# A change to a kernel

A Trainium2 kernel in raw Bass. Each change is traced through the code before it is run; then its result is given, and at the end why.

## The inputs

From the reference program:

~~~python
D_MODEL = 1024
BATCH = 1
SEQ = 512
DEPTH = 2
N_A_LAYERS = DEPTH // 2
N_B_LAYERS = DEPTH - N_A_LAYERS
CONV_WIDTH = 31
N_HEADS = 16
HEAD_DIM = D_MODEL // N_HEADS
D_FF = 4 * D_MODEL
D_PLE = 256
Q_BLOCK = 128
EPS = 1e-6
NEG_BIG = -1e30
DEPTH_2 = 1
LRU_WIDTH = 512
LRU_HEADS = 8
LRU_HEAD_DIM = LRU_WIDTH // LRU_HEADS
LRU_CONV = 4
LRU_C = 8.0
MOBA_HEADS = 8
MOBA_HEAD_DIM = 64
MOBA_WIDTH = MOBA_HEADS * MOBA_HEAD_DIM
MOBA_BLOCK = 256
MOBA_TOPK = 3
MOBA_Q_CHUNK = 16
MEM_LEN = 256
XATTN_HEADS = 4
XATTN_HEAD_DIM = 128
XATTN_WIDTH = XATTN_HEADS * XATTN_HEAD_DIM
N_BRANCH = 3
IN_COLS = 2 * LRU_WIDTH + 3 * MOBA_WIDTH + XATTN_WIDTH + N_BRANCH * D_MODEL
D_FF_2 = 3 * D_MODEL
FFN_CONV = 3
NORM_EPS = 1e-6
_drawn_inputs = setup_inputs
def setup_inputs(seed=0):
    out = dict(first_inputs(seed))
    for name, value in second_inputs(seed + 1).items():
        if name != "x":
            out[name + "_2"] = value
    return out
def setup_inputs(seed=0):
    import zlib
    import numpy as np
    out = dict(_drawn_inputs(seed))
    spreads = {}
    factors = {'mix_norm': 2.74,
     'conv_b_pw1': 5.219,
     'conv_b_dw': 2.767,
     'conv_ln_b': 5.596,
     'kv_norm': 4.45,
     'ple_norm': 8.0,
     'mix_norm_gain_2': 3.655,
     'lru_b_a_2': 29.157,
     'lru_b_x_2': 8.0,
     'mem_norm_gain_2': 8.0,
     'ffn_norm_gain_2': 10.471,
     'ffn_conv_b_2': 29.439,
     'final_norm_gain_2': 22.872,
     'lru_conv_b_2': 3.156}
    for name, (base, spread) in spreads.items():
        noise = np.random.default_rng([zlib.crc32(name.encode()), seed]).standard_normal(out[name].shape)
        drawn = base * np.exp(spread * noise) if base else spread * noise
        out[name] = __import__('jax').numpy.asarray(drawn.astype(out[name].dtype))
    for name, factor in factors.items():
        out[name] = (out[name] * factor).astype(out[name].dtype)
    return out
~~~

## The kernel

This version passes the check below. Parts that the changes do not touch are left out, as marked.

~~~python
from contextlib import ExitStack
import concourse.bass as bass
from concourse import mybir
F32 = mybir.dt.float32
F32R = mybir.dt.float32r
BF16 = mybir.dt.bfloat16
ALU = mybir.AluOpType
ACT = mybir.ActivationFunctionType
AX = mybir.AxisListType
P = 128
S = 512
D = 1024
# ... lines 13 to 72 left out
def build(nc, hbm, out):
# ... lines 74 to 135 left out
    with ExitStack() as ctx:
# ... lines 137 to 492 left out
        def _(pe):
# ... lines 494 to 710 left out
            def head_attention(at, n, queries, keys, values, before):
                t0, N = at["step"], 4 * n
# ... lines 713 to 746 left out
                for i in range(N + 4):
                    if i < N:
                        S_(i)
                    if 3 <= i < N + 3:
# ... lines 751 to 765 left out
            def memory_attention():
                at, N = xat, 16
# ... lines 768 to 793 left out
                for i in range(N + 4):
                    if i < N:
                        S_(i)
                    if i in (1, N):
                        slab_ws(Pos(gxg["slab"] + i // N), Pos(gxg["blk"] + i // N), A)
                    if 3 <= i < N + 3:
# ... lines 800 to 890 left out
        def _(act):
# ... lines 892 to 1146 left out
            def head_attention(at, X, k0, n):
                t0, N = at["step"], 4 * n
# ... lines 1149 to 1163 left out
                for i in range(N + 3):
                    for s in (2 * i, 2 * i + 1):
                        if i >= 3:
                            C_(s - 6)
                        if i < N:
# ... lines 1169 to 1186 left out
            def memory_attention():
                at, N = xat, 16
# ... lines 1189 to 1202 left out
                for i in range(N + 3):
                    if i >= 3:
                        C_(i - 3)
                    if i < N:
# ... lines 1207 to 1331 left out
        def _(v):
# ... lines 1333 to 1555 left out
            v.wait_ge(rstd_done, gate[0]["norm"] + 1)
            for k in range(8):
                bp = Pos(gq["blk"])
                wait_blk(v, bp, k)
                b = bp.slot(4, k)
                stt(qT[:, k], gp[:, b], 0.125, rstd[:], ALU.mult, ALU.mult).then_inc(evac[b], 1)
                for n in range(2 * k - 2, min(2 * k, 8)):
                    if n >= 0:
                        low_h(kvsplit, n, A, "kv")
                if k == 5:
                    v.wait_ge(wf_hi_done, 1)
                    tt(wf_parts[:, :, 32:48], wf[:], f32(wf_parts[:, :, 0:16]), ALU.subtract).then_inc(wf_split, 1)
            def v_blocks(at, dst, n):
                for s in range(n):
                    for t in range(QB):
                        bp = Pos(at["blk"] + 4 * s)
                        wait_blk(v, bp, t)
                        b = bp.slot(4, t)
                        v.tensor_scalar(dst[:, t, HALF * s:HALF * s + HALF], gp[:, b], rcol[:, t:t + 1], None,
                                        ALU.mult).then_inc(evac[b], 1)
            R = slice(0, 16)
            f_, ax, e, z, z2, pl = T[R, 0], T[R, 1], T[R, 2], T[R, 3], U[R, 0], U[R, 1]
            chain = [0]
            def link(ins):
                chain[0] += 1
                ins.then_inc(f_chain, 1)
                v.wait_ge(f_chain, chain[0])
            def log1p_z(e, z, z2, rd, lk):
                lk(v.tensor_scalar(z2, e, 2.0, None, ALU.add))
                lk(v.reciprocal(rd, z2))
                lk(tt(z, e, rd, ALU.mult))
                lk(tt(z2, z, z, ALU.mult))
            def log1p_series(z, z2, pl, lk):
                lk(v.tensor_scalar(pl, z2, ATANH[-1], None, ALU.mult))
                for cf in ATANH[-2::-1]:
                    lk(stt(pl, pl, cf, z2, ALU.add, ALU.mult))
                lk(stt(pl, pl, 1.0, z, ALU.add, ALU.mult))
            for k in range(8):
                scaled(kT[:, k], Pos(gk["blk"]), k)
                if k == 0:
                    v.wait_ge(f_stat, 1)
                    link(tt(f_, ms[R, 2], rstd[R], ALU.mult))
                    link(tt(z2, ms[32:48, 2], rstd[32:48], ALU.mult))
                    link(tt(f_, f_, z2, ALU.add))
                    v.tensor_scalar(f_, f_, par[R, COL["b_f"]:COL["b_f"] + 1], None, ALU.add).then_inc(f_v, 1)
                    v.wait_ge(f_v, 1)
                    stt(ax, f_, -1.0, f_, ALU.mult, ALU.max).then_inc(f_v, 1)
                if k == 1:
                    v.wait_ge(f_exp, 1)
                    log1p_z(e, z, z2, ax, link)
                if k == 3:
                    log1p_series(z, z2, pl, link)
                if k == 5:
                    link(v.tensor_scalar(f_, f_, 0.0, None, ALU.min))
                    link(stt(pl, pl, 2.0, f_, ALU.mult, ALU.subtract))
                    link(v.memset(z2, 1.0))
                    v.tensor_tensor_scan(z, z2, pl, 0.0, ALU.mult, ALU.add).then_inc(f_v, 1)
            v.wait_ge(col_done, 1)
            v_blocks(gv, v_s, 2)
            def head_attention(at, X, k0, n, bias_of, ready):
                t0, N = at["step"], 4 * n
                def B_(s):
                    j, qb, hh = s // 8, ROW_TILE[s // 2 % 4], s % 2
                    w = (qb + 1) * P
                    if s % 8 < 2:
                        ready(2 * j + hh)
                    v.wait_ge(scored, t0 + s + 1)
                    if s >= 8:
                        v.wait_ge(transposed, t0 + s - 7)
                    v.sem_inc(step_open, 1)
                    v.tensor_tensor_reduce(prob_of[2 * qb + hh][:, 0:w], (ms, gp)[s // 2 % 2][:, hh, 0:w], bias_of(2 * j + hh, qb, w), -1.0, 3e38,
                                           ALU.add, ALU.min, nmax[:, s % 8:s % 8 + 1]).then_inc(biased, 1)
                def R_(i):
                    r, qb = 2 * i % 8, ROW_TILE[i % 4]
                    v.wait_ge(exped, t0 + 2 * i + 2)
                    v.reciprocal(rinv[:, r:r + 2], rsum[:, r:r + 2]).then_inc(sum_inv, 2)
                    v.wait_ge(sum_inv, t0 + 2 * i + 2)
                    for hh in range(2):
                        p = prob_of[2 * qb + hh][:, 0:(qb + 1) * P]
                        v.tensor_scalar(p, p, rinv[:, r + hh:r + hh + 1], None, ALU.mult).then_inc(weighted, 1)
# ... lines 1636 to 1649 stand in the diff
            for k in range(9):
                if k < 8:
                    add_h(Pos(wo["blk"]), k)
                if k >= 1:
                    prep(wo, k - 1, B, "ffn1")
            chain_sp = [0]
            def link_sp(ins):
                chain_sp[0] += 1
                ins.then_inc(sp_chain, 1)
                v.wait_ge(sp_chain, chain_sp[0])
            lam = par[:, COL["lam"]:COL["lam"] + 4]
            link_sp(stt(sp[:, 0], lam, -1.0, lam, ALU.mult, ALU.max))
            v.wait_ge(sp_e, 1)
            log1p_z(sp[:, 1], sp[:, 2], sp[:, 3], sp[:, 5], link_sp)
            log1p_series(sp[:, 2], sp[:, 3], sp[:, 4], link_sp)
            link_sp(v.tensor_scalar(sp[:, 6], lam, -1.0, 0.0, ALU.mult, ALU.max))
            link_sp(stt(sp[:, 6], sp[:, 4], 2.0, sp[:, 6], ALU.mult, ALU.add))
            link_sp(v.tensor_scalar(sp[:, 7], sp[:, 6], 4.0, None, ALU.mult))
            assert chain_sp[0] == SP_OPS
            ffn_layer(1, B, A)
            def link_fin(ins, n):
                ins.then_inc(fin_chain, 1)
                v.wait_ge(fin_chain, n)
            v.wait_ge(col_stat, 2)
            link_fin(v.tensor_scalar(colv[:], ms[:, 1, 0:QB], EPS, None, ALU.add), 1)
            link_fin(v.reciprocal(colv[:], colv[:]), 2)
            link_fin(tt(colv2[:], ms[:, 1, QB:2 * QB], colv[:], ALU.mult), 3)
            link_fin(v.tensor_scalar(colv2[:], colv2[:], EPS, None, ALU.add), 4)
            link_fin(v.reciprocal(colv2[:], colv2[:]), 5)
            tt(colv2[:], colv2[:], colv[:], ALU.mult).then_inc(col_var, 1)
            diagonal(2, fin_diag)
            diagonal(3, var_diag)
            v.wait_ge(row_done, 3)
            v.tensor_copy(rstd[:], ms[:, 0]).then_inc(fin_rows, 1)
            v.wait_ge(fin_rows, 1)
            for k in range(4):
                bp = Pos(gqx["blk"])
                wait_blk(v, bp, k)
                stt(qx[:, k], gp[:, bp.slot(4, k)], float(P) ** -0.5, rstd[:], ALU.mult, ALU.mult).then_inc(evac[bp.slot(4, k)], 1)
            v.wait_ge(row_done, 4)
            v.tensor_copy(var[:], ms[:, 2]).then_inc(fin_rows, 1)
            def memory_attention():
                at, N = xat, 16
                t0 = at["step"]
                def M_(i):
                    v.wait_ge(scored, t0 + i + 1)
                    v.tensor_reduce(nmax[:, i % 4:i % 4 + 1], ms[:, i % 2, 0:MEM], AX.X, ALU.max, negate=True).then_inc(biased, 1)
                def R_(i):
                    r = i % 4
                    v.wait_ge(exped, t0 + i + 1)
                    v.reciprocal(rinv[:, r:r + 1], rsum[:, r:r + 1]).then_inc(sum_inv, 1)
                    v.wait_ge(sum_inv, t0 + i + 1)
                    p = prob[:, r, 0:MEM]
                    v.tensor_scalar(p, p, rinv[:, r:r + 1], None, ALU.mult).then_inc(weighted, 1)
# ... lines 1704 to 1716 stand in the diff
                at = br[n]
                for half in range(2):
                    bp = Pos(at["blk"] + 8 * half)
                    if n != 2 and half:
                        v.wait_ge(gm_done, at["gm"] + 4)
                    for c in range(4):
                        scaled(T[:, c], bp, c)
                    for c in range(4):
                        v.wait_ge(sg_done, at["sg"] + 4 * half + c + 1)
                        wait_blk(v, bp, 4 + c)
                        b, m = bp.slot(4, 4 + c), merged[:, 4 * half + c]
                        if n == 2:
                            tt(m, gp[:, b], T[:, c], ALU.mult).then_inc(evac[b], 1)
                        else:
                            tt(T[:, c], gp[:, b], T[:, c], ALU.mult).then_inc(evac[b], 1)
                            wait_evac(v, bp, 4 + c)
                            tt(m, m, T[:, c], ALU.add).then_inc(gm_done, 1)
                        if n == 1 and half:
                            low(mrg["split"], c, a_lo[:, c], merged[:, c], a_hi[:, c])
            v.wait_ge(pad_zero, 2)
            for j in range(4):
                scaled(xap[:, j, 3:], Pos(gxg["blk"]), j)
            for j in range(4):
                scaled(ga[:, j], Pos(gxg["blk"] + 4), j)
                for t in range(4):
                    src = xap[:, j, t:t + S]
                    if t == 0:
                        wait_evac(v, Pos(gxg["blk"]), j)
                        m = v.tensor_scalar(xc[:, j], src, col("lru_w", j), col("lru_b", j), ALU.mult, ALU.add)
                    else:
                        v.wait_ge(xa_c, 4 * j + t)
                        m = stt(xc[:, j], src, col("lru_w", 4 * t + j), xc[:, j], ALU.mult, ALU.add)
                    m.then_inc(xa_c, 1)
            lch = [0]
            def link_l(ins):
                lch[0] += 1
                ins.then_inc(l_chain, 1)
                v.wait_ge(l_chain, lch[0])
            def lru_move(j):
                for hh in range(2):
                    v.wait_ge(l_gate, 2 * j + hh + 1)
                    v.tensor_copy(km[64 * hh:64 * hh + 64, 1], ms[64 - 64 * hh:128 - 64 * hh, hh]).then_inc(l_moved, 1)
            def lru_root(j):
                v.wait_ge(l_act, 5 * j + 4)
                if j:
                    v.wait_ge(lo_done, lru["split"] + j)
                link_l(v.tensor_scalar(U[:, 0], km[:, 3], 1.0, None, ALU.add))
                link_l(v.reciprocal(U[:, 0], U[:, 0]))
                link_l(v.tensor_scalar(km[:, 2], U[:, 0], 2.0, -1.0, ALU.mult, ALU.add))
            def lru_input(j):
                v.wait_ge(l_act, 5 * j + 5)
                link_l(tt(ms[:, 3], ms[:, 3], U[:, 0], ALU.mult))
                link_l(stt(ms[:, 3], ms[:, 3], 2.0, km[:, 1], ALU.mult, ALU.mult))
                link_l(tt(ms[:, 3], ms[:, 3], xc[:, j], ALU.mult))
            def lru_scan(j):
                link_l(v.tensor_tensor_scan(ms[:, 2], km[:, 2], ms[:, 3], 0.0, ALU.mult, ALU.add))
                v.wait_ge(gelu_done, j + 1)
                tt(ms[:, 3], ms[:, 2], ga[:, j], ALU.mult).then_inc(l_y, 1)
            def lru_low(j):
                low(lru["split"], j, b_lo[:, j], ms[:, 3], b_hi[:, j])
            def gate_in(half, c):
                scaled(T[:, c], Pos(br[2]["blk"] + 8 * half), c)
            def gate_out(half, c):
                bp = Pos(br[2]["blk"] + 8 * half)
                v.wait_ge(sg_done, br[2]["sg"] + 4 * half + c + 1)
                wait_blk(v, bp, 4 + c)
                b = bp.slot(4, 4 + c)
                tt(merged[:, 4 * half + c], gp[:, b], T[:, c], ALU.mult).then_inc(evac[b], 1)
            for half in range(2):
                gate_in(half, 0)
                gate_in(half, 1)
                lru_move(2 * half)
                lru_root(2 * half)
                gate_in(half, 2)
                lru_input(2 * half)
                gate_in(half, 3)
                lru_scan(2 * half)
                gate_out(half, 0)
                lru_low(2 * half)
                gate_out(half, 1)
# ... lines 1797 to 1987 left out
~~~

## The check

Each version is built for the chip and then run in the instruction-level simulator with its race detector on. The run must end, and the outputs must be finite and agree with the reference within bounds. A version can fail by a data race, a semaphore race, a deadlock, NaN or inf, wrong values, a read of memory that it has not written, or a refusal by the build. The simulator fills memory that was never written with NaN and refuses most reads of bytes that still belong to an earlier tile. The race detector takes semaphore waits and drains, with what follows from them, as order. Queue order serves between TensorE's matmuls and transposes, except in the row-tile case below; on another engine it does not order a compute instruction's write after an earlier compute instruction's read, whatever the distance. It also counts as data races, when nothing orders them, two engines on one PSUM bank and 32-partition quadrant, reads included; two matmuls from different row tiles of one tiling mode into one bank and quadrant; and two Pool instructions in which different Q7 cores both read or both write the same 16 partitions, the cores being counted from each operand's start partition. A wait on an engine's compute instruction covers its earlier compute instructions. Most reads of SBUF or PSUM bytes last written under another tensor's name are refused, padding included.

## Change 1, to the kernel above

~~~diff
--- before.py
+++ after.py
@@ -1636,14 +1636,14 @@
                 def L_(j):
                     v.wait_ge(hi_done, at["split"] + j + 1)
                     tt(X[1][:, k0 + j], gp[:, 2 + j % 2], f32(X[0][:, k0 + j]), ALU.subtract).then_inc(lo_done, 1)
-                for i in range(N + 1):
+                for i in range(N + 2):
                     if i < N:
                         B_(2 * i)
                         B_(2 * i + 1)
-                    if i:
+                    if i >= 9 and i % 4 == 1:
+                        L_((i - 9) // 4)
+                    if 1 <= i <= N:
                         R_(i - 1)
-                    if i >= 8 and i % 4 == 0:
-                        L_(i // 4 - 2)
                 L_(n - 1)
             head_attention(fox, A, 0, 8, lambda r, qb, w: fbias[:, r % 4, 0:w],
                            lambda r: v.wait_ge(bias_ready[r % 4], 16 * (r // 4 + 1)))
@@ -1704,13 +1704,13 @@
                 def L_(j):
                     v.wait_ge(hi_done, at["split"] + j + 1)
                     tt(b_lo[:, 4 + j], gp[:, 2 + j % 2], f32(b_hi[:, 4 + j]), ALU.subtract).then_inc(lo_done, 1)
-                for i in range(N + 1):
+                for i in range(N + 2):
                     if i < N:
                         M_(i)
-                    if i:
+                    if i >= 9 and i % 4 == 1:
+                        L_((i - 9) // 4)
+                    if 1 <= i <= N:
                         R_(i - 1)
-                    if i >= 8 and i % 4 == 0:
-                        L_(i // 4 - 2)
                 L_(3)
             memory_attention()
             def branch(n, last=False):
~~~

### Trace

1. Hunks, in order.
 - Hunk 1, Vector `head_attention`: the loop grows from `range(N + 1)` to `range(N + 2)`. `L_` moves from trips 8, 12, … (after `R_`) to trips 9, 13, … (between `B_` and `R_`), and `R_` is now guarded by `1 <= i <= N`. It touches the reads of PSUM `gp[:, 2 + j % 2]` and of `X[0]`, the write of `X[1][:, k0 + j]`, the wait on `hi_done` and the increment of `lo_done`, relative to `biased`, `sum_inv` and `weighted`.
 - Hunk 2, Vector `memory_attention`: the same move, with N = 16, `b_lo[:, 4 + j]`, `b_hi[:, 4 + j]` and `gp[:, 2 + j % 2]`.

2. Indices of hunk 1 for the printed call, n = 8, N = 32.
 - Before, i = 8, 12, …, 32 gave `L_(0)` to `L_(6)`, with `L_(7)` after the loop.
 - After, i = 9 gives (9-9)//4 = 0, i = 13 gives 1, i = 17 gives 2, and i = 33 gives 6. `L_(7)` follows.
 - Each j appears once, in ascending order, so `lo_done` has the same count. For n = 4 the trips are 9, 13 and 17, for j = 0, 1, 2, then `L_(3)`.

3. Indices of `R_`.
 - Before, `if i:` over 1..32 gave `R_(0)` to `R_(31)`. After, `1 <= i <= N` gives the same set.
 - At i = 33, `B_` is blocked by `i < N` and `R_` by `i <= N`, so only `L_(6)` is issued. `exped` and `sum_inv` are never asked for a step beyond the last.

4. The resulting Vector order, for general j.
 - Old: B pair 4j+8, R 4j+7, L_j, B pair 4j+9, R 4j+8.
 - New: B pair 4j+8, R 4j+7, B pair 4j+9, L_j, R 4j+8.
 - The only exchange is `L_(j)` with the two `B_` instructions of trip 4j+9.
 - For j = 0 these are s = 18 and 19. For j = 3 (i = 21) they are s = 42 and 43.
 - For j = 6 trip 33 has no `B_`. The old order was R_31, L_6, L_7, and the new order is the same.

5. Can `L_(j)` now wait for a `hi_done` that never comes?
 - The line is `v.wait_ge(hi_done, at["split"] + j + 1)`.
 - In the old order that value had to be reachable with B through 4j+8 and R through 4j+7 done. In the new order B through 4j+9 and R through 4j+7 are done.
 - The Vector engine has offered a superset of the old progress, so nothing that `hi_done` needs from it has been withheld. The Scalar lines that raise it are left out, but this argument does not need their position.

6. Can the moved-ahead `B_` wait for something that needs `L_(j)`?
 - For j = 0, `B_(18)` waits `scored >= t0 + 19` and, since s >= 8, `transposed >= t0 + 11`. `B_(19)` needs 20 and 12.
 - The TensorE loop issues `S_(i)` first in each trip, and a second group under `3 <= i < N + 3`, which is i-3. The range to N + 4 leaves room for a group at i-4. The bodies of these groups are left out.
 - `S_(9)` is at TensorE trip 9. Transposes up to count 12 are steps 0..11, which are pairs 0..5, and pair 5 falls in trip 8.
 - Bank 2 holds the output of j = 0, and its next owner is j = 2, whose first probabilities are pair 8. Those must be weighted by `R_(8)`, which the Vector engine issues after `L_(0)` in both orders.
 - So the natural rewrite of bank 2 lies behind `R_(8)`, at TensorE trip 11 or 12, after `S_(9)`. The output of j = 1, at pairs 4 to 7, is in bank 3 and has no earlier owner in this call.

7. The same question in the middle, j = 3, trip 21.
 - `B_(42)` waits `scored` 43 and `transposed` 35. `B_(43)` waits 44 and 36, which is pairs 0..17.
 - The output of j = 4 (pairs 16..19, bank 2) replaces j = 2, whose `L_(2)` was issued at trip 17.
 - `L_(3)` protects bank 3 against j = 5, which starts at pair 20. Its `weighted` comes from `R_(20)`, issued after `L_(3)` in trip 21. No cycle appears. The exact `lo_done` wait on TensorE is left out.

8. Does anything lose an order it had only implicitly?
 - A `weighted` wait covers earlier Vector instructions. `R_(4j+8)` still follows `L_(j)`, so a TensorE wait on its `weighted` increments covers the bank read as before.
 - A `biased` wait for s = 8j+18 or 8j+19 used to cover `L_(j)` and no longer does. The users of those counts are the exponentials of pair 4j+9 and the rewrite of its score slot.
 - That score slot is `(ms, gp)[s // 2 % 2][:, hh]`, hence bank 0 or 1 of either tensor, and `L_` reads `gp` bank 2 or 3. The rewrite of bank 2 + j % 2 needs pair 4j+8 weighted, which closes through `R_`.

9. Bank conflicts.
 - The Trainium skill's page on PSUM says that two engines on one bank and quadrant raise an error, reads included.
 - `L_(j)` reads `gp[:, 2 + j % 2]` after the `hi_done` wait, so the Scalar read of that bank is over. The next TensorE write there is the one in steps 6 and 8. With `L_` later by two instructions, both bounds stand.

10. Vector hazards among neighbours.
 - `B_` writes `prob_of[...]` and `nmax`. `L_` writes `X[1][:, k0 + j]`. `R_` writes `rinv` and the probabilities.
 - `L_` shares no bytes with either neighbour, so the exchange leaves no write unordered against a read on this engine.
 - `nmax[:, s % 8]` and `rinv` keep their relative order, since B and R are not exchanged with each other.

11. `ready` in the moved `B_`.
 - It runs when `s % 8 < 2`. In trip 4j+9, s % 8 is 2 or 3, so no `bias_ready` wait moved ahead of `L_`.

12. Hunk 2.
 - With N = 16, the old trips 8, 12, 16 become 9, 13, 17, and j = 0, 1, 2 then `L_(3)` are kept.
 - `M_(9)` now precedes `L_(0)`, and `M_(13)` precedes `L_(1)`. `M_` waits only `scored >= t0 + i + 1` and reads `ms[:, i % 2]`, apart from `gp`.
 - At i = 16 only `R_(15)` is issued, then `L_(2)` and `L_(3)`, exactly the old tail.
 - TensorE also has `slab_ws` at trips 1 and N. Trip 1 precedes `S_(9)`. Trip 16 is past `S_(13)`, the last score needed before `L_(1)`, and the `L_(2)` tail is unchanged. Its body is left out.
 - `R_(8)` and `R_(12)` still follow `L_(0)` and `L_(1)`, so the argument of step 8 holds.

13. Operands and values.
 - `L_` keeps one PSUM input, one SBUF input and an SBUF output. Each subtraction gets the same operands, so results are unchanged.

14. Weighing. The change delays each low-part subtraction by one score trip, keeps it before the next `R_`, and leaves counts and tail intact. The riskiest access is the later read of `gp[:, 2 + j % 2]` against the TensorE rewrite for j+2. The `weighted` increments in `R_(4j+8)`, still issued after `L_(j)`, close it. What remains uncertain is an unseen early `lo_done` wait on TensorE, which the printed schedule gives no reason to expect. The forecast is that the version passes.

Verdict before the run: it passes the check (chance of passing: 90 in 100).

### Result

The version passed the check. It also gave the right result on a Trainium2 chip.

## Why change 1 passed

A near version deadlocked:

~~~text
DeadlockException: Deadlock detected!
simulate(): machine quiescent with 22 timeline(s) still parked — deadlock:
  core 0 I-10588: parked on SemWait { wait: SyncWait { sync_type: semaphore, id: 106, ant_name: Some("evacuated0"), wait_mode: sem_ge_imm, wait_value: Some(37), wait_reg: None }, receive_overhead_ns: 8 }
  core 0 I-13472: parked on SemWait { wait: SyncWait { sync_type: semaphore, id: 104, ant_name: Some("blk_done"), wait_mode: sem_ge_imm, wait_value: Some(145), wait_reg: None }, receive_overhead_ns: 7 }
[cut]
~~~

From that version to this one:

~~~diff
--- before.py
+++ after.py
@@ -1637,5 +1637,5 @@
                     v.wait_ge(hi_done, at["split"] + j + 1)
                     tt(X[1][:, k0 + j], gp[:, 2 + j % 2], f32(X[0][:, k0 + j]), ALU.subtract).then_inc(lo_done, 1)
-                for i in range(N + 1):
+                for i in range(N + 2):
                     if i < N:
                         B_(2 * i)
@@ -1643,5 +1643,5 @@
                     if i >= 9 and i % 4 == 1:
                         L_((i - 9) // 4)
-                    if i:
+                    if 1 <= i <= N:
                         R_(i - 1)
                 L_(n - 1)
@@ -1705,10 +1705,10 @@
                     v.wait_ge(hi_done, at["split"] + j + 1)
                     tt(b_lo[:, 4 + j], gp[:, 2 + j % 2], f32(b_hi[:, 4 + j]), ALU.subtract).then_inc(lo_done, 1)
-                for i in range(N + 1):
+                for i in range(N + 2):
                     if i < N:
                         M_(i)
                     if i >= 9 and i % 4 == 1:
                         L_((i - 9) // 4)
-                    if i:
+                    if 1 <= i <= N:
                         R_(i - 1)
                 L_(3)
~~~

The move most easily breaks at the tail. `L_` now runs only on trips with `i % 4 == 1`, so for n = 8 (N = 32) `L_(6)` falls on trip 33. `range(N + 2)` supplies that trip, and `1 <= i <= N` keeps it from issuing `R_(32)`, which would wait for an `exped` count beyond the last step. In `memory_attention` (N = 16), trip 17 issues `L_(2)`.

The near version kept `range(N + 1)`. Its trips 9 to 29 gave `L_(0)` to `L_(5)`, then `L_(7)`. `lo_done` rose seven times instead of eight, and the low part of block 6 was never written. In `memory_attention` it gave `L_(0)`, `L_(1)` and `L_(3)`. The count rule comes from the code: every `L_` carries one `.then_inc(lo_done, 1)`, and later waits use absolute totals.

The message names `evacuated0` at 37 and `blk_done` at 145, not `lo_done`. Those are likely engines parked downstream of a `lo_done` wait. Which call stalled first is not shown.

In the middle, `L_(j)` moves only behind the next `B_` pair or `M_`. It still precedes `R_(4j+8)`, whose `weighted` increments stand before bank `2 + j % 2` can be rewritten for j + 2.

The trace in hindsight. The forecast was right. Step 2 decided it, with trip 33 giving `L_(6)`, and step 3 with the guard on `R_`. Together they show what the near version lacked.

Step 14 is false in "delays each low-part subtraction by one score trip". In the n = 8 call only j = 0 to 5 pass behind a `B_` pair, and `L_(6)` and `L_(7)` keep their place, as step 4 says. In `memory_attention` only j = 0 and 1 move.

Steps 6, 7, 8 and 12 rested on left-out TensorE bodies, including where transposes, bank rewrites and `lo_done` waits sit. The pass settles in the simulator the doubt about an early `lo_done` wait, and the chip run gave the right result too.

To carry over. When a software-pipelined step is moved to a different loop residue, list its indices through the last trip and check that the range still reaches the final one. Check also that the added trip does not run the other steps past their end, because absolute semaphore totals depend on both counts.
